# A change to a kernel

A Trainium2 kernel in Tile. Each change is traced through the code before it is run; then its result is given, and at the end why.

## The inputs

From the reference program:

~~~python
D_MODEL = 1024
BATCH = 1
SEQ = 2048
DEPTH = 1
DEC_BATCH = 8
DEC_SEQ = 16
PAST_LEN = 2048
CHUNK = 64
RET_HEADS = 4
RET_DK = 128
RET_DV = 128
RET_THETA = 10000.0
RET_W = RET_HEADS * RET_DV
SWA_HEADS = 8
SWA_KV_HEADS = 2
SWA_HD = 64
SWA_REP = SWA_HEADS // SWA_KV_HEADS
SWA_WINDOW = 128
SWA_NB = SWA_WINDOW // CHUNK
SWA_ROT_DIM = SWA_HD // 4
SWA_THETA = 500000.0
SWA_W = SWA_HEADS * SWA_HD
MIX_W = RET_W + SWA_W
D_FF = 4 * D_MODEL
PROJ_SPLITS = (RET_HEADS * RET_DK, RET_HEADS * RET_DK, RET_W, RET_W, SWA_W, SWA_KV_HEADS * SWA_HD, SWA_KV_HEADS * SWA_HD)
PROJ_OFFSETS = tuple(int(o) for o in np.cumsum(PROJ_SPLITS)[:-1])
PROJ_W = int(sum(PROJ_SPLITS))
ALPHA = (2.0 * DEPTH) ** 0.25
BETA = (8.0 * DEPTH) ** -0.25
LN_EPS = 1e-5
GN_EPS = 1e-5
NEG_INF = -1e30
kernel_name = "hybrid_retention_swa_streaming_step"
_drawn_inputs = setup_inputs
def setup_inputs(seed: int = 0) -> dict:
    key = jax.random.key(seed)
    ks = jax.random.split(key, 16)
    win = min(SWA_WINDOW, PAST_LEN)
    f32 = jnp.float32
    return {
        "x_prompt": jax.random.normal(ks[0], (BATCH, SEQ, D_MODEL), f32),
        "x_sample": jax.random.normal(ks[1], (DEC_BATCH, DEC_SEQ, D_MODEL), f32),
        "cache_swa_k": jax.random.normal(ks[2], (DEPTH, DEC_BATCH, win, SWA_KV_HEADS, SWA_HD), f32),
        "cache_swa_v": jax.random.normal(ks[3], (DEPTH, DEC_BATCH, win, SWA_KV_HEADS, SWA_HD), f32),
        "state_ret": 0.5 * jax.random.normal(ks[4], (DEPTH, DEC_BATCH, RET_HEADS, RET_DK, RET_DV), f32),
        "w_in": jax.random.normal(ks[5], (DEPTH, D_MODEL, PROJ_W), f32) * D_MODEL ** -0.5,
        "ret_gn_w": 1.0 + 0.02 * jax.random.normal(ks[6], (DEPTH, RET_W), f32),
        "swa_sinks": 0.5 * jax.random.normal(ks[7], (DEPTH, SWA_HEADS), f32),
        "w_out": jax.random.normal(ks[8], (DEPTH, MIX_W, D_MODEL), f32) * (MIX_W ** -0.5) * BETA,
        "ln1_w": 1.0 + 0.02 * jax.random.normal(ks[9], (DEPTH, D_MODEL), f32),
        "ln1_b": 0.02 * jax.random.normal(ks[10], (DEPTH, D_MODEL), f32),
        "w_up": jax.random.normal(ks[11], (DEPTH, D_MODEL, D_FF), f32) * D_MODEL ** -0.5,
        "w_down": jax.random.normal(ks[12], (DEPTH, D_FF, D_MODEL), f32) * (D_FF ** -0.5) * BETA,
        "ln2_w": 1.0 + 0.02 * jax.random.normal(ks[13], (DEPTH, D_MODEL), f32),
        "ln2_b": 0.02 * jax.random.normal(ks[14], (DEPTH, D_MODEL), f32),
    }
def setup_inputs(seed=0):
    import zlib
    import numpy as np
    out = dict(_drawn_inputs(seed))
    spreads = {}
    factors = {'ret_gn_w': 23.077,
     'swa_sinks': 64.0,
     'ln1_w': 2.733,
     'ln1_b': 2.766,
     'ln2_w': 7.536,
     'ln2_b': 7.888,
     'cache_swa_k': 2.799}
    for name, (base, spread) in spreads.items():
        noise = np.random.default_rng([zlib.crc32(name.encode()), seed]).standard_normal(out[name].shape)
        drawn = base * np.exp(spread * noise) if base else spread * noise
        out[name] = __import__('jax').numpy.asarray(drawn.astype(out[name].dtype))
    for name, factor in factors.items():
        out[name] = (out[name] * factor).astype(out[name].dtype)
    return out
~~~

## The kernel

This version passes the check below. Parts that the changes do not touch are left out, as marked.

~~~python
import math
from contextlib import ExitStack
import concourse.bass as bass
import concourse.tile as tile
from concourse import mybir
from concourse._compat import with_exitstack
F32 = mybir.dt.float32
F32R = mybir.dt.float32r
AF = mybir.ActivationFunctionType
ALU = mybir.AluOpType
AX = mybir.AxisListType
P = 128
DM = 1024
KT = 8
NT = 17
SAMPLE = 16
RH = 4
DK = 128
FB = 32
FG = 2
# ... lines 21 to 37 left out
class Sched:
    ALIEN, OWN = 0.2, 0.07
    def __init__(self):
        self.free = {"PE": 0.0, "ACT": 0.0, "DVE": 0.0, "POOL": 0.0, "SP": 0.0, "DMA": 0.0}
        self.wr, self.rd, self.fence = {}, {}, {}
        self.tasks, self.seq, self.clock, self.inside = [], 0, 0.0, False
    @property
    def now(self):
        return max(self.clock, self.free["PE"])
    @staticmethod
    def region(ap):
# ... lines 49 to 52 left out
        st = max(1, dims[0][0])
# ... lines 54 to 64 left out
    def ready(self, *aps, eng="PE"):
        out = 0.0
        for ap in aps:
            name, reg = self.region(ap)
            if name:
                out = max(out, self.latest(self.wr, name, reg, eng), self.fence.get(name, 0.0))
        return out
    def soon(self, *aps):
        return self.ready(*aps) + MARGIN
# ... lines 74 to 92 left out
    def run(self, eng, fn, outs, ins, cost):
        end = self.start_of(eng, outs, ins) + cost
        self.free[eng] = end
        self.note(eng, outs, ins, end)
        fn()
        return end
    def last(self, name):
        return max([t for tab in (self.wr, self.rd) for t, _ in tab.get(name, {}).values()] + [0.0])
    def add(self, gen):
        self.seq += 1
        t = [self.now, self.seq, gen, False]
        self.tasks.append(t)
        self.step(t)
        return t
# ... lines 107 to 114 left out
    def pump(self):
        while self.tasks:
            t = min(self.tasks, key=lambda t: (t[0], t[1]))
            if t[0] > self.now:
                return
            self.step(t)
    def until(self, cond):
        n = 0
        while not cond():
            t = min(self.tasks, key=lambda t: (t[0], t[1]))
            self.clock = max(self.clock, t[0])
            self.step(t)
            n += 1
            assert n < 20000, "the tasks wait for each other"
@with_exitstack
def tile_layer(ctx: ExitStack, tc: tile.TileContext, A: dict, O: dict):
# ... lines 131 to 143 stand in the diff
    tag_of = {}
    def room(tag, n=1):
        return live[tag] + n <= CAP[tag]
    def take(tag, shape, dt=F32):
        if not room(tag):
            assert not S.inside, f"no room in {tag}"
            S.until(lambda: room(tag))
        live[tag] += 1
        cnt[0] += 1
        t = (psp if tag in PS else sb).tile(shape, dt, tag=tag, bufs=CAP[tag], name=f"{tag}_{ph[0]}_{cnt[0]}")
        name = t.tensor.name if hasattr(t, "tensor") else t.name
        tag_of[name] = tag
        S.fence[name] = min(freed[tag])
        freed[tag].remove(S.fence[name])
        return t
    def drop(*tiles):
        for t in tiles:
            name = t.tensor.name if hasattr(t, "tensor") else t.name
            tag = tag_of.pop(name)
            live[tag] -= 1
            freed[tag].append(S.last(name) + S.ALIEN)
            for tab in (S.wr, S.rd):
                tab.pop(name, None)
    def wait_room(tag, n=1):
        while not room(tag, n):
            yield S.now + 0.3
    def tiny(n, tag="tiny"):
        cnt[0] += 1
        return sb.tile([P, n], F32, tag=tag, bufs=40 if tag == "tiny" else 6, name=f"{tag}_{ph[0]}_{cnt[0]}")
    def size(ap):
        n = 1
        for d in ap.shape[1:]:
            n *= d
# ... lines 177 to 186 stand in the diff
        kw = {"scale": scale}
        if bias is not None:
            kw["bias"] = bias
        if accum is not None:
            kw["accum_out"] = accum
        n = len(aps(scale, bias, accum))
        S.run("ACT", lambda: nc.scalar.activation(out, in_, func, **kw), aps(out, accum), aps(in_, scale, bias),
              0.06 + 0.83e-3 * size(out) + 0.09 * n)
    def acopy(out, in_):
        S.run("ACT", lambda: nc.scalar.copy(out, in_), [out], [in_], 0.06 + 0.83e-3 * size(out))
    def dcost(out):
        return 0.067 + 1.04e-3 * size(out)
    def vcopy(out, in_):
        S.run("DVE", lambda: nc.vector.tensor_copy(out, in_), [out], [in_], dcost(out))
# ... lines 201 to 205 left out
    def vtt(out, a, b, op):
        S.run("DVE", lambda: nc.vector.tensor_tensor(out, a, b, op), [out], [a, b], dcost(out))
    def gtt(out, a, b, op):
        S.run("POOL", lambda: nc.gpsimd.tensor_tensor(out, a, b, op), [out], [a, b], 0.13 + 2.3e-3 * size(out) + (0.2 if op == ALU.pow else 0.0))
    def vstt(out, a, sc, b, op0, op1):
        S.run("DVE", lambda: nc.vector.scalar_tensor_tensor(out, a, sc, b, op0, op1), [out], aps(a, sc, b), dcost(out))
# ... lines 212 to 214 left out
        S.run("DVE", fn, [out], aps(a, s1_, s2_), dcost(out))
    def vmax(out, in_):
        S.run("DVE", lambda: nc.vector.tensor_reduce(out, in_, AX.X, ALU.max), [out], [in_], dcost(in_))
# ... lines 218 to 225 left out
    def dma(out, in_):
        t = S.start_of("SP", [out], [in_])
        S.free["SP"] = t + 0.06
        on_chip = out if hasattr(out.tensor, "slot_key") else in_
        nbytes = on_chip.shape[0] * size(on_chip) * 4
        end = max(S.free["DMA"], t + 1.1) + nbytes / 359e3
        S.free["DMA"] = end
        S.note("DMA", [out], [in_], end + 1.0)
        nc.sync.dma_start(out=out, in_=in_)
    def split(h, l, src):
        acopy(h, src)
        hf = h.bitcast(F32)
        tv = S.start_of("DVE", [l], [src, hf]) + dcost(l)
        tg = S.start_of("POOL", [l], [src, hf]) + 0.13 + 2.3e-3 * size(l) + POOL_BIAS
        if src.tensor.name.startswith("raw") and tg < tv:
            gtt(l, src, hf, ALU.subtract)
        else:
            vtt(l, src, hf, ALU.subtract)
# ... lines 244 to 254 left out
    state = [cpool.tile([P, P], F32, name=f"state{h}") for h in range(RH)]
    at = [0] * RH
    def load_constants():
        dma(cst, A["cst"])
        dma(vec[:, 0:4], A["gnw"])
        dma(vec[:, 4:9], A["sink"])
# ... lines 261 to 300 stand in the diff
                sl = slice(i * DM // n, (i + 1) * DM // n)
                yield from idle()
# ... lines 303 to 316 stand in the diff
        for gi, b in xlist:
            w = P * len(GROUPS[gi][3 * b:3 * b + 3])
# ... lines 319 to 328 stand in the diff
                dma(r, src.rearrange("(p k t) -> p k t", p=P, k=2))
                xraws[gi, b, p] = r
                xissued.add((gi, b, p))
    def x_splitter():
        for gi, b in xlist:
            w = P * len(GROUPS[gi][3 * b:3 * b + 3])
            for p in range(4):
                while (gi, b, p) not in xraws:
# ... lines 337 to 353 stand in the diff
            vts(t, var, eps, None, ALU.add)
        else:
            vtt(t, var, eps, ALU.add)
        yield S.ready(t, eng="POOL")
        gtt(r, t, mhalf, ALU.pow)
        yield S.ready(r, eng="DVE") - 0.3
        return r
    def norm_task(zs, wt, bt, st):
        mv = tiny(2)
        bn_aggr(mv, st.rearrange("p (c x) -> p c x", c=2))
        r = yield from rstd_task(mv[:, 1:2], LN_EPS)
        w_ = [wt[:, 512 * i:512 * i + 512] for i in range(2)]
        b_ = [bt[:, 512 * i:512 * i + 512] for i in range(2)]
        t = max(S.start_of("ACT", [zs[0]], [zs[0], r]) + 0.7, S.free["POOL"]) + 2.7 + POOL_BIAS
        helped = t < S.start_of("DVE", [zs[0]], [r]) + 2.6
        if helped:
            nb = tiny(1)
            vstt(nb, mv[:, 0:1], -1.0, r, ALU.mult, ALU.mult)
            act(zs[0], zs[0], AF.Identity, scale=r, bias=nb)
        for i in range(helped, 2):
            vstt(zs[i], zs[i], mv[:, 0:1], w_[i], ALU.subtract, ALU.mult)
        for i in range(helped, 2):
            vstt(zs[i], zs[i], r, b_[i], ALU.mult, ALU.add)
        if helped:
            yield S.ready(zs[0], eng="POOL")
            gtt(zs[0], zs[0], w_[0], ALU.mult)
            gtt(zs[0], zs[0], b_[0], ALU.add)
    def load_ln(i):
        w, b = take("kvln", [P, DM]), take("kvln", [P, DM])
# ... lines 383 to 408 stand in the diff
            dma(O["swa_k_" + nm], krf)
            dma(O["swa_v_" + nm], vall[:, si, :])
        yield S.soon(krf)
# ... lines 412 to 418 stand in the diff
        yield from wait_room("u3")
        qs = take("u3", [P, 8, 64])
        qf = qs.rearrange("p h d -> p (h d)")
# ... lines 422 to 429 stand in the diff
        for j in range(4):
            transpose(tp[:, j, :], qf[:, P * j:P * j + P])
        drop(qs)
        nb = 8 if t == SAMPLE else 2
        copy(qT.rearrange("p (c j t) -> p c j t", c=nb, j=4), tp.rearrange("p j (c t) -> p c j t", c=nb))
        drop(tp)
    def swa_task(tiles, slot, sq_tasks, qTs, kTall, vall, mixs):
        gsl = [slice(0, 64), slice(64, 128)]
        for ti, t in enumerate(tiles):
            if t == SAMPLE:
                continue
            while not sq_tasks[ti] or not sq_tasks[ti][3]:
                yield S.now + 0.5
# ... lines 443 to 445 left out
            for c in range(2):
# ... lines 447 to 496 left out
                yield from wait_room("sw")
# ... lines 498 to 504 left out
    def swa_sample_task(ti, si, sq_tasks, qTs, kTall, vall, mix):
# ... lines 506 to 508 left out
        for hb in range(2):
            yield from wait_room("u3", 5)
            kt, cv, vn = take("u3", [P, 4, 144]), take("u3", [P, 4, P]), take("u3", [32, 4, P])
# ... lines 512 to 521 left out
            for pr in range(2):
# ... lines 523 to 559 left out
                yield from wait_room("sw")
# ... lines 561 to 566 left out
                for g in range(2):
                    gs = slice(64 * g, 64 * g + 64)
                    for i in range(2):
                        b = 4 * hb + 2 * pr + i
                        copy(mix[gs, :, 16 * b:16 * b + 16], ov[gs, i, 64 * g:64 * g + 64].rearrange("p (j t) -> p j t", j=4))
                drop(ov)
            drop(kt, cv, vn)
        drop(qT)
# ... lines 575 to 584 stand in the diff
        act(gt, ps[:, 384:512], AF.Tanh, scale=0.5)
        acopy(v, ps[:, 256:384])
# ... lines 587 to 593 stand in the diff
        yield S.soon(r)
        yield from wait_room("rt")
        bk = take("rt", [P, 4, P])
        transpose(bk[:, 0, :], q)
# ... lines 598 to 600 left out
        yield S.soon(qk)
        sp, op, kv = bk[:, 2, :], bk[:, 3, :], bk[:, 0, :]
        matmul(sp, qk[:, 1, :], qk[:, 0, :], True, True)
        vstt(sm, sp, cst[:, C_KS + col:C_KS + col + 1], btri if smp else tri, ALU.mult, ALU.mult)
        yield S.soon(sm)
        s = state[h]
        alone = t == 0
        if smp:
            matmul(op, sm, v, True, False)
            for hb in range(2):
                yield from wait_room("u3", 4)
# ... lines 612 to 620 left out
                yield from wait_room("sw")
# ... lines 622 to 631 left out
        else:
            while at[h] != t:
                yield S.now + 0.3
            matmul(op, sm, v, True, alone)
            if not alone:
                matmul(op, qk[:, 0, :], s, False, True)
            matmul(kv, k, vd, True, True)
# ... lines 639 to 642 left out
        if not smp:
            if alone:
                vcopy(s, kv)
            else:
# ... lines 647 to 672 stand in the diff
        for nh in (1, 0):
            yield S.ready(z[nh], eng="SP")
            dma(O["y"][t][:, 512 * nh:512 * nh + 512], z[nh])
            drop(z[nh])
    def mix_task(halves, box, last):
        for half in halves:
            yield from wait_room("u3", 2)
            a, b = take("u3", [P, 4, P], F32R), take("u3", [P, 4, P], F32R)
            split(a, b, half)
            if last:
# ... lines 683 to 704 stand in the diff
    ps = take("mm", [P, 512])
    for _ in range(WARM):
        matmul(ps, warm[:, 0:P], warm, True, True)
    drop(ps, warm)
    S.free["PE"] = 0.0
    S.add(x_splitter())
    S.add(weight_splitter())
    load_constants()
    for gi, tiles in enumerate(GROUPS):
        n = len(tiles)
        blocks = [tiles[i:i + 3] for i in range(0, n, 3)]
        goff = sum(len(g) for g in GROUPS[:gi])
        slot = {t: i + 1 for i, t in enumerate(sorted(tiles))}
        def proj(ti, keys, width, last_w, last_x):
# ... lines 719 to 736 stand in the diff
        if gi:
            acopy(kTall[:, 0:P], carry[:, 0, :])
# ... lines 739 to 755 stand in the diff
            kv_tasks.append(S.add(kv_task(tiles[ti], slot[tiles[ti]], proj(ti, keys, 256, ti == n - 1, False), kTall, vall)))
        ph[0] = f"{gi}sq"
        mixr = [None] * n
        mixs, qTs, sq_tasks = [None] * n, [None] * n, [None] * n
        keys = [(gi, "sq", p) for p in range(4)]
        swa = []
        for ti, t in enumerate(tiles):
            ps = proj(ti, keys, 512, ti == n - 1, False)
            if ti == 0:
                finish(*kv_tasks)
                if gi < len(GROUPS) - 1:
                    acopy(carry[:, 0, :], kTall[:, n * P:n * P + P])
                    acopy(carry[:, 1, :], vall[:, n, :])
            qTs[ti] = take("y", [P, 512])
            mixs[ti] = take("y", [P, 4, P])
            sq_tasks[ti] = S.add(sq_task(t, ps, qTs[ti]))
# ... lines 772 to 788 stand in the diff
            if h == 2 and SAMPLE in tiles:
                finish(*swa)
                ti = tiles.index(SAMPLE)
                swa.append(S.add(swa_sample_task(ti, slot[SAMPLE], sq_tasks, qTs, kTall, vall, mixs[ti])))
            for ti, t in enumerate(tiles):
                if h == RH - 1 and ti == n - 1:
                    finish(*swa)
                    stage_mix(units[0])
                ps = proj(ti, keys, 512, ti == n - 1, h == RH - 1 and (ti % 3 == 2 or ti == n - 1))
                if h == 0:
                    mixr[ti] = take("y", [P, 4, P])
                ret_tasks[h, ti] = S.add(ret_task(t, h, ps, rope[:, ti, :], mixr[ti]))
        ph[0] = f"{gi}out"
        finish(*swa)
# ... lines 803 to 809 stand in the diff
            nh, ti = u
            t = tiles[ti]
            if ui + 1 < len(units):
                stage_mix(units[ui + 1])
            finish(mts[u])
            ps = take("mm", [P, 512])
            for kt in range(KT):
                key = (gi, "out", nh, kt // 2)
                hw, lw_ = weight(key)
# ... lines 819 to 825 stand in the diff
            z[ti][nh] = take("y", [P, 512])
            vstt(z[ti][nh], xrs[u], ALPHA, ps, ALU.mult, ALU.add)
            drop(ps, xrs[u])
            if not nh:
# ... lines 830 to 869 stand in the diff
                    y = z[ti][nh]
                    if fs[0] == 0:
                        vstt(y, y, ALPHA, ps, ALU.mult, ALU.add)
                    else:
                        vtt(y, y, ps, ALU.add)
                    drop(ps)
                    if last:
# ... lines 877 to 901 stand in the diff
    import numpy as np
    f4 = np.float32
    c = np.zeros((P, C_ALL), np.float64)
    i = np.arange(P)
    for s in range(2):
        n = i % 16 if s else i
        L = 16 if s else P
        for h in range(RH):
# ... lines 910 to 926 left out
    rope = np.concatenate([np.cos(a), np.sin(a)], 1).reshape(NT, P, P)
    return c.astype(f4), rope[[t for g in GROUPS for t in g]].astype(f4)
def kernel(**inputs):
# ... lines 930 to 934 left out
    I = {k: np.asarray(v) for k, v in inputs.items()}
# ... lines 936 to 943 left out
    def pieces(w, per):
        r, c = w.shape
        return w.reshape(r // (per * P), per, P, c).transpose(0, 2, 1, 3).reshape(-1, P, per * c)
    wret = np.stack([pieces(np.concatenate([w_in[:, 512 * i + P * h:512 * i + P * h + P] for i in range(4)], 1), 2)
                     for h in range(RH)])
    wsq = pieces(w_in[:, 2048:2560].reshape(DM, 2, 4, 64).transpose(0, 2, 1, 3).reshape(DM, 512), 2)
    wskv = pieces(w_in[:, 2560:2816], 4)
    w_out = I["w_out"][0]
    w_out = np.concatenate([w_out[:512], w_out[512:].reshape(2, 4, 64, DM).transpose(1, 0, 2, 3).reshape(512, DM)], 0)
    wout = np.stack([pieces(w_out[:, 512 * i:512 * i + 512], 2) for i in range(2)])
    wup = I["w_up"][0].reshape(KT, P, FB, P).transpose(2, 1, 0, 3).reshape(FB, P, DM)
    sinks = I["swa_sinks"][0]
    sink = np.concatenate([np.repeat(sinks.reshape(4, 2).T, 64, axis=0), np.repeat(sinks, 16)[:, None]], 1)
    cst, rope = _constants()
# ... lines 958 to 968 left out
    feeds, A, O = {}, {}, {}
    for k, a in arrays.items():
        a = np.ascontiguousarray(a)
        feeds[f"in_{k}_dram"] = a
        A[k] = nc.dram_tensor(f"in_{k}_dram", a.shape, _mybir.dt.from_np(a.dtype), kind="ExternalInput").ap()
    for k, s in outs.items():
        O[k] = nc.dram_tensor(f"out_{k}_dram", s, _mybir.dt.float32, kind="ExternalOutput").ap()
# ... lines 976 to 978 left out
    R = {k: res[f"out_{k}_dram"] for k in outs}
# ... lines 980 to 984 left out
~~~

## The check

Each version is built for the chip and then run in the instruction-level simulator with its race detector on. The run must end, and the outputs must be finite and agree with the reference within bounds. A version can fail by a data race, a semaphore race, a deadlock, NaN or inf, wrong values, a read of memory that it has not written, or a refusal by the build. The simulator fills memory that was never written with NaN and refuses most reads of bytes that still belong to an earlier tile. Tile gives a tile its slot at its first write; tiles of one tag take their slots in the order in which the code first writes them, while other ready work may be reordered; a deadlock over slots is found when the kernel is built. The race detector takes semaphore waits and drains, with what follows from them, as order. Queue order serves between TensorE's matmuls and transposes, except in the row-tile case below; on another engine it does not order a compute instruction's write after an earlier compute instruction's read, whatever the distance. It also counts as data races, when nothing orders them, two engines on one PSUM bank and 32-partition quadrant, reads included; two matmuls from different row tiles of one tiling mode into one bank and quadrant; and two Pool instructions in which different Q7 cores both read or both write the same 16 partitions, the cores being counted from each operand's start partition. A wait on an engine's compute instruction covers its earlier compute instructions. Most reads of SBUF or PSUM bytes last written under another tensor's name are refused, padding included.

## Change 1, to the kernel above

~~~diff
--- before.py
+++ after.py
@@ -131,13 +131,13 @@
     nc = tc.nc
     cpool = ctx.enter_context(tc.tile_pool(name="cpool", bufs=1))
     sb = ctx.enter_context(tc.tile_pool(name="sb", bufs=1))
+    dpool = ctx.enter_context(tc.tile_pool(name="dpool", bufs=1, space=bass.MemoryType.DRAM))
     psp = ctx.enter_context(tc.tile_pool(name="psp", bufs=1, space=bass.MemoryType.PSUM))
     ctx.enter_context(tc.manual_schedule())
     S = Sched()
     cnt = [0]
     ph = [""]
-    CAP = {"xT": 4, "w": 15, "raw": 5, "y": 17, "u3": 8, "s1": 6, "s05": 10, "kvln": 2, "xr": 2, "rope": 1,
-           "mm": 2, "rt": 2, "sw": 4}
+    CAP = {"xT": 14, "w": 10, "raw": 4, "y": 19, "u3": 8, "st": 2, "kvln": 2, "mm": 2, "rt": 2, "sw": 4}
     PS = ("mm", "rt", "sw")
     live = {k: 0 for k in CAP}
     freed = {k: [0.0] * n for k, n in CAP.items()}
@@ -177,10 +177,11 @@
         return n
     def aps(*xs):
         return [x for x in xs if x is not None and not isinstance(x, (int, float))]
-    def matmul(out, lhsT, rhs, start, stop):
+    def matmul(out, lhsT, rhs, start, stop, again=False):
         n = size(rhs)
-        cost = max(0.110, n * 0.4167e-3 + 0.003) if rhs.dtype == F32R else max(0.214, n * 1.67e-3)
-        S.run("PE", lambda: nc.tensor.matmul(out, lhsT, rhs, start=start, stop=stop), [out], [lhsT, rhs], cost)
+        cost = max(0.110, n * 0.4167e-3 + 0.0135) if rhs.dtype == F32R else max(0.214, n * 1.67e-3)
+        S.run("PE", lambda: nc.tensor.matmul(out, lhsT, rhs, start=start, stop=stop, skip_group_check=again),
+              [out], [lhsT, rhs], cost)
     def transpose(out, in_):
         S.run("PE", lambda: nc.tensor.transpose(out, in_, ident), [out], [in_], 0.110)
     def act(out, in_, func, scale=1.0, bias=None, accum=None):
@@ -261,40 +262,60 @@
         nc.gpsimd.memset(mhalf, -0.5)
         nc.gpsimd.tensor_scalar_mul(gnh, vec[:, 0:4], 0.5)
         nc.gpsimd.tensor_scalar_mul(nsink, sink, -1.0)
-    NG = FB // FG
+    NF = FB // FG
+    LEFT = ("11", "S3", "S2", "S1", "12", "S4", "22")
+    kept = [[dpool.tile([P, DM], F32, name=f"kept_{j}_{i}") for i in range(7)] for j in range(NF)]
+    def left_order(j, made):
+        if j == 0:
+            chain = ("S3", "S1", "S2", "S4") if made else ("S3", "S2", "S1", "S4")
+            return [(0, "11"), (0, "12"), (1, "11"), (1, "12")] + [(0, o) for o in chain] + \
+                   [(1, o) for o in chain] + [(0, "22"), (1, "22")]
+        return [(j, o) for o in (("11", "S3", "S1", "S2", "12", "S4", "22") if made else LEFT)]
     wseq = []
     for gi in range(len(GROUPS)):
-        wseq += [((gi, "kv", p), A["wskv"][p]) for p in range(2)]
-        wseq += [((gi, "sq", p), A["wsq"][p]) for p in range(4)]
-        wseq += [((gi, "ret", h, p), A["wret"][h, p]) for h in range(RH) for p in range(4)]
-        wseq += [((gi, "out", nh, p), A["wout"][nh, p]) for nh in range(2) for p in range(4)]
-        up_ = [[((gi, "up", f), A["wup"][f]) for f in range(fg * FG, fg * FG + FG)] for fg in range(NG)]
-        dn_ = [[((gi, "dn", f), A["wdn"][f]) for f in range(fg * FG, fg * FG + FG)] for fg in range(NG)]
+        wseq += [("raw", (gi, "kv", p), A["wskv"][p]) for p in range(2)]
+        wseq += [("raw", (gi, "sq", p), A["wsq"][p]) for p in range(4)]
+        wseq += [("raw", (gi, "ret", h, p), A["wret"][h, p]) for h in range(RH) for p in range(4)]
+        wseq += [("raw", (gi, "out", nh, p), A["wout"][nh, p]) for nh in range(2) for p in range(4)]
+        up_ = {}
+        for j in [0] + list(range(2, NF)):
+            fs = range(4) if j == 0 else range(2 * j, 2 * j + 2)
+            up_[j] = [("up", (gi, "up", f), A["wup"][f]) for f in fs] if gi == 0 else []
+            up_[j] += [("op", (gi, "op") + jo, None) for jo in left_order(j, gi == 0)]
+        dn_ = [[("raw", (gi, "dn", f), A["wdn"][f]) for f in range(fg * FG, fg * FG + FG)] for fg in range(NF)]
         wseq += up_[0]
-        for fg in range(NG - 2):
-            wseq += up_[fg + 1] + dn_[fg]
-        wseq += up_[NG - 1] + dn_[NG - 2] + dn_[NG - 1]
+        for j in range(2, NF):
+            wseq += dn_[j - 2] + up_[j]
+        wseq += dn_[NF - 2] + dn_[NF - 1]
     raws, pieces = {}, {}
     def weight_loader():
-        for key, src in wseq:
+        for kind, key, src in wseq:
             if key[1:] == ("sq", 0):
                 while not all((key[0], b, 3) in xissued for b in range((len(GROUPS[key[0]]) + 2) // 3)):
                     yield S.now + 0.3
-            yield from wait_room("raw", 3)
+            if kind == "op":
+                continue
+            yield from wait_room("raw", 1 if kind == "up" else 2)
             r = take("raw", [P, DM])
-            if key == wseq[0][0]:
+            if key == wseq[0][1]:
                 dma(r[:, 0:512], src[:, 0:512])
                 dma(r[:, 512:1024], src[:, 512:1024])
             else:
                 dma(r, src)
             raws[key] = r
     def weight_splitter():
-        for key, src in wseq:
+        temps = {}
+        for kind, key, src in wseq:
+            if kind == "up":
+                continue
+            if kind == "op":
+                yield from left_operand(key, temps)
+                continue
             while key not in raws:
                 yield S.now + 0.3
             yield from wait_room("w", 2)
             r = raws.pop(key)
-            yield S.ready(r[:, 0:512] if key == wseq[0][0] else r, eng="ACT")
+            yield S.ready(r[:, 0:512] if key == wseq[0][1] else r, eng="ACT")
             h, l = take("w", [P, DM], F32R), take("w", [P, DM], F32R)
             n = 2 if key[1] in ("ret", "sq", "kv", "out") else 1
             for i in range(n):
@@ -303,14 +324,61 @@
                 split(h[:, sl], l[:, sl], r[:, sl])
             drop(r)
             pieces[key] = (h, l)
+    def left_operand(key, temps):
+        gi, _, j, o = key
+        if gi:
+            yield from wait_room("w")
+            w = take("w", [P, DM], F32R)
+            dma(w.bitcast(F32), kept[j][LEFT.index(o)])
+            pieces[key] = (w[:, 0:512], w[:, 512:1024])
+            owner[key] = w
+            return
+        while (0, "up", 2 * j) not in raws or (0, "up", 2 * j + 1) not in raws:
+            yield S.now + 0.3
+        r0, r1 = raws[0, "up", 2 * j], raws[0, "up", 2 * j + 1]
+        a = {"11": r0[:, 0:512], "12": r0[:, 512:1024], "21": r1[:, 0:512], "22": r1[:, 512:1024]}
+        yield S.ready(r0, r1, eng="DVE")
+        if o in ("S3", "S1"):
+            while not room("st"):
+                yield S.now + 0.3
+            temps[o] = take("st", [P, 512])
+        yield from idle()
+        if o == "S3":
+            vtt(temps[o], a["11"], a["21"], ALU.subtract)
+        elif o == "S1":
+            vtt(temps[o], a["21"], a["22"], ALU.add)
+        elif o == "S2":
+            vtt(temps["S1"], temps["S1"], a["11"], ALU.subtract)
+        elif o == "S4":
+            vtt(temps["S1"], a["12"], temps["S1"], ALU.subtract)
+        src = a.get(o) or temps["S3" if o == "S3" else "S1"]
+        yield from wait_room("w")
+        w = take("w", [P, DM], F32R)
+        yield S.ready(src, eng="ACT")
+        split(w[:, 0:512], w[:, 512:1024], src)
+        if o == "S3":
+            drop(temps.pop("S3"))
+        if o == "S4":
+            drop(temps.pop("S1"))
+        if o == "22":
+            drop(raws.pop((0, "up", 2 * j)), raws.pop((0, "up", 2 * j + 1)))
+        yield S.ready(w, eng="SP") - 0.3
+        dma(kept[j][LEFT.index(o)], w.bitcast(F32))
+        pieces[key] = (w[:, 0:512], w[:, 512:1024])
+        owner[key] = w
     def idle(eng="DVE", slack=SLACK):
         while S.free[eng] > S.now + slack:
             yield S.now + 0.2
     def weight(key):
         S.until(lambda: key in pieces)
         return pieces[key]
+    owner = {}
     def done_with(key):
-        drop(*pieces.pop(key))
+        p = pieces.pop(key)
+        if key in owner:
+            drop(owner.pop(key))
+        else:
+            drop(*p)
     xraws, xblocks, xcount, xissued = {}, {}, {}, set()
     xlist = [(gi, b) for gi, tiles in enumerate(GROUPS) for b in range((len(tiles) + 2) // 3)]
     def x_loader():
@@ -319,10 +387,11 @@
             off = (sum(len(g) for g in GROUPS[:gi]) + 3 * b) * P * DM
             while open_x[0] < gi:
                 yield S.now + 0.3
-            yield from wait_room("xT", 2)
-            xblocks[gi, b] = (take("xT", [P, KT, 384], F32R), take("xT", [P, KT, 384], F32R))
             xcount[gi, b] = 0
             for p in range(4):
+                if p % 2 == 0:
+                    yield from wait_room("xT", 2)
+                    xblocks[gi, b, p // 2] = (take("xT", [P, 4, 384], F32R), take("xT", [P, 4, 384], F32R))
                 yield from wait_room("raw")
                 r = take("raw", [P, 2, w])
                 src = A["xt"][off + 2 * P * w * p:off + 2 * P * w * (p + 1)]
@@ -337,17 +406,25 @@
                     yield S.now + 0.3
                 r = xraws.pop((gi, b, p))
                 yield S.ready(r, eng="ACT")
-                h, l = xblocks[gi, b]
+                h, l = xblocks[gi, b, p // 2]
+                k = 2 * (p % 2)
                 yield from idle()
-                split(h[:, 2 * p:2 * p + 2, 0:w], l[:, 2 * p:2 * p + 2, 0:w], r)
+                split(h[:, k:k + 2, 0:w], l[:, k:k + 2, 0:w], r)
                 drop(r)
                 xcount[gi, b] = p + 1
+    def x_at(gi, b, kt, sl):
+        S.until(lambda: xcount.get((gi, b), -1) > kt // 2)
+        h, l = xblocks[gi, b, kt // 4]
+        return h[:, kt % 4, sl], l[:, kt % 4, sl]
+    def x_drop(gi, b):
+        for kk in range(2):
+            drop(*xblocks.pop((gi, b, kk)))
     open_x = [0]
-    def mm3(ps, lh, ll, rh, rl, first, last):
+    def mm3(ps, lh, ll, rh, rl, first, last, again=False):
         S.pump()
-        matmul(ps, lh, rh, first, False)
-        matmul(ps, lh, rl, False, False)
-        matmul(ps, ll, rh, False, last)
+        matmul(ps, lh, rh, first, False, again)
+        matmul(ps, lh, rl, False, False, again)
+        matmul(ps, ll, rh, False, last, again)
     def rstd_task(var, eps):
         t, r = tiny(1), tiny(1)
         if isinstance(eps, float):
@@ -383,26 +460,26 @@
         dma(w, A["ln"][2 * i].partition_broadcast(P))
         dma(b, A["ln"][2 * i + 1].partition_broadcast(P))
         return w, b
-    def rope_small(x, nh, t):
+    def rope_small(x, nh, t, ab):
         c = cst[:, C_RS + 16 * t:C_RS + 16 * t + 8]
         s = cst[:, C_RS + 16 * t + 8:C_RS + 16 * t + 16]
         xv = x[:, :, 0:16].rearrange("p h (u f) -> p h u f", u=2)
-        a, b = take("s05", [P, nh, 2, 8]), take("s05", [P, nh, 2, 8])
+        a = ab[:, 0:16 * nh].rearrange("p (h u f) -> p h u f", u=2, f=8)
+        b = ab[:, 16 * nh:32 * nh].rearrange("p (h u f) -> p h u f", u=2, f=8)
         vtt(a, xv, c.unsqueeze(1).unsqueeze(1).broadcast_to([P, nh, 2, 8]), ALU.mult)
         vtt(b, xv, s.unsqueeze(1).unsqueeze(1).broadcast_to([P, nh, 2, 8]), ALU.mult)
         vtt(xv[:, :, 0, :], a[:, :, 0, :], b[:, :, 1, :], ALU.subtract)
         vtt(xv[:, :, 1, :], a[:, :, 1, :], b[:, :, 0, :], ALU.add)
-        drop(a, b)
     def kv_task(t, si, ps, kTall, vall):
-        yield from wait_room("s05", 3)
-        kr = take("s05", [P, 2, 64])
-        krf = kr.rearrange("p g d -> p (g d)")
+        yield from wait_room("xT")
+        kb = take("xT", [P, 256])
+        krf = kb[:, 0:P]
+        kr = krf.rearrange("p (g d) -> p g d", g=2)
         acopy(krf, ps[:, 0:P])
         acopy(vall[:, si, :], ps[:, P:2 * P])
         drop(ps)
         yield S.ready(krf, eng="DVE")
-        yield from wait_room("s05", 2)
-        rope_small(kr, 2, t)
+        rope_small(kr, 2, t, kb[:, P:2 * P])
         if t >= NT - 2:
             nm = "p" if t == NT - 2 else "s"
             yield S.ready(krf, eng="SP")
@@ -412,7 +489,7 @@
         yield from wait_room("rt")
         tp = take("rt", [P, P])
         transpose(tp, krf)
-        drop(kr)
+        drop(kb)
         copy(kTall[:, (si) * P:(si + 1) * P], tp)
         drop(tp)
     def sq_task(t, ps, qT):
@@ -422,8 +499,10 @@
         act(qf, ps, AF.Copy, scale=0.125)
         drop(ps)
         yield S.ready(qf, eng="DVE")
-        yield from wait_room("s05", 2)
-        rope_small(qs, 8, t)
+        yield from wait_room("xT")
+        qb = take("xT", [P, 256])
+        rope_small(qs, 8, t, qb)
+        drop(qb)
         yield S.soon(qf)
         yield from wait_room("rt")
         tp = take("rt", [P, 4, P])
@@ -575,10 +654,10 @@
     def ret_task(t, h, ps, rope_t, mix):
         smp = t == SAMPLE
         col = h + (4 if smp else 0)
-        while not (room("s1", 3) and room("s05", 4)):
-            yield S.now + 0.3
-        r, a, b = [take("s1", [P, 2, 2, 64]) for _ in range(3)]
-        v, gt, vd, sm = [take("s05", [P, P]) for _ in range(4)]
+        yield from wait_room("xT")
+        bundle = take("xT", [P, 1280])
+        r, a, b = [bundle[:, 256 * i:256 * i + 256].rearrange("p (x u f) -> p x u f", x=2, u=2) for i in range(3)]
+        v, gt, vd, sm = [bundle[:, 768 + P * i:768 + P * i + P] for i in range(4)]
         pq = ps[:, 0:256].rearrange("p (x u f) -> p x u f", x=2, u=2)
         vtt(a, pq, rope_t[:, 0:64].unsqueeze(1).unsqueeze(1).broadcast_to([P, 2, 2, 64]), ALU.mult)
         vtt(b, pq, rope_t[:, 64:128].unsqueeze(1).unsqueeze(1).broadcast_to([P, 2, 2, 64]), ALU.mult)
@@ -587,7 +666,7 @@
         vtt(r[:, :, 0, :], a[:, :, 0, :], b[:, :, 1, :], ALU.subtract)
         vtt(r[:, :, 1, :], a[:, :, 1, :], b[:, :, 0, :], ALU.add)
         vstt(gt, gt, 1.0, ps[:, 384:512], ALU.add, ALU.mult)
-        drop(ps, b)
+        drop(ps)
         q = r[:, 0].rearrange("p u f -> p (u f)")
         k = r[:, 1].rearrange("p u f -> p (u f)")
         act(vd, v, AF.Copy, scale=cst[:, C_VS + col:C_VS + col + 1])
@@ -647,26 +726,64 @@
                 vstt(s, s, gamma_pow(h, P), kv, ALU.mult, ALU.add)
             if t == NT - 2:
                 dma(O["ret_p"][h], s)
-        drop(r, a, v, vd)
         rs = yield from rstd_task(mv[:, 1:2], cst[:, C_E2 + col:C_E2 + col + 1])
         vstt(sm, op, mv[:, 0:1], gt, ALU.subtract, ALU.mult)
         vts(sm, sm, rs, None, ALU.mult)
-        drop(gt)
         yield S.soon(sm)
         transpose(bk[:, 1, :], sm)
-        drop(sm)
+        drop(bundle)
         act(mix[:, h, :], bk[:, 1, :], AF.Copy, scale=gnh[:, h:h + 1])
         drop(bk)
-    def ln1_task(z, wt, bt, dst_h, dst_l, st):
+    def ln1_task(ti, n, z, wt, bt, st, R, made, part):
         yield from norm_task(z, wt, bt, st)
-        for i in range(2):
-            yield S.soon(z[i])
+        odd = ti == n - 1 and n % 2
+        roles = ((0, 0, 64), (1, 64, 128)) if odd else ((ti % 2, 0, P),)
+        o = P * (ti // 2)
+        w = 64 if odd else P
+        for kk in range(2):
+            yield S.soon(z[kk])
             yield from wait_room("sw")
             tp = take("sw", [P, 4, P])
             for j in range(4):
-                transpose(tp[:, j, :], z[i][:, P * j:P * j + P])
-            dh, dl = dst_h[:, 4 * i:4 * i + 4, :], dst_l[:, 4 * i:4 * i + 4, :]
-            split(dh, dl, tp)
+                transpose(tp[:, j, :], z[kk][:, P * j:P * j + P])
+            for role, c0, c1 in roles:
+                x = tp[:, :, c0:c1]
+                def put(name, src):
+                    h, l = R[name]
+                    split(h[:, :, o:o + w], l[:, :, o:o + w], src)
+                key = ti // 2
+                if role == 0:
+                    yield from wait_room("y")
+                    t = take("y", [P, 4, w])
+                    acopy(t, x)
+                    put("11" if kk == 0 else "21", x)
+                    part[key, kk] = t
+                    made.add((key, 0, kk))
+                elif kk == 0:
+                    while (key, 0, 0) not in made:
+                        yield S.now + 0.3
+                    t1 = part[key, 0]
+                    vtt(t1, x, t1, ALU.subtract)
+                    yield from wait_room("y")
+                    t3 = take("y", [P, 4, w])
+                    acopy(t3, x)
+                    put("T1", t1)
+                    part[key, 2] = t3
+                else:
+                    while (key, 0, 1) not in made:
+                        yield S.now + 0.3
+                    t1, t4, t3 = part[key, 0], part[key, 1], part[key, 2]
+                    vtt(t3, x, t3, ALU.subtract)
+                    vtt(t1, x, t1, ALU.subtract)
+                    put("22", x)
+                    put("T3", t3)
+                    drop(t3)
+                    yield S.now
+                    put("T2", t1)
+                    vtt(t4, t4, t1, ALU.subtract)
+                    put("T4", t4)
+                    drop(t1, t4)
+                    made.add((key, 1))
             drop(tp)
     def ln2_task(t, z, wt, bt, st):
         yield from norm_task(z, wt, bt, st)
@@ -683,22 +800,44 @@
                 drop(half)
             box.append((a, b))
             yield S.now
-    def swish_task(ps, hh, hl):
-        yield from wait_room("xr")
-        n = size(ps)
-        sq = take("xr", [P, n])
-        act(sq, ps, AF.Relu)
+    def square_split(c, parts):
+        vstt(c, c, 0.0, c, ALU.max, ALU.mult)
+        yield S.ready(c, eng="ACT")
+        for sl, hh, hl in parts:
+            acopy(hh, c[:, sl])
+        yield S.ready(hh, eng="DVE")
+        for sl, hh, hl in parts:
+            vtt(hl, c[:, sl], hh.bitcast(F32), ALU.subtract)
+        drop(c)
+    def keep_task(ps, w, box):
+        yield S.ready(ps, eng="ACT")
+        while not box and not room("y"):
+            yield S.now + 0.3
+        c = take("y", [P, w])
+        acopy(c, ps)
+        box.append(c)
+    def add_task(box, ps, last, parts):
+        yield S.ready(ps, eng="DVE")
+        while not box:
+            yield S.now + 0.1
+        c = box[0]
+        vtt(c, c, ps, ALU.add)
+        if last:
+            drop(ps)
+        box.append(True)
+        yield S.now
+        yield from square_split(c, parts)
+    def direct_task(ps, w, parts):
+        yield S.ready(ps, eng="ACT")
+        yield from wait_room("y")
+        c = take("y", [P, w])
+        act(c, ps, AF.Relu)
         drop(ps)
-        yield S.ready(sq, eng="DVE")
-        vtt(sq, sq, sq, ALU.mult)
-        yield S.ready(sq, eng="ACT")
-        acopy(hh, sq)
-        yield S.ready(hh, eng="DVE")
-        vtt(hl, sq, hh.bitcast(F32), ALU.subtract)
-        drop(sq)
+        yield S.ready(c, eng="DVE")
+        yield from square_split(c, parts)
     def finish(*tasks):
         S.until(lambda: all(t[3] for t in tasks))
-    warm = take("xr", [P, 512])
+    warm = take("y", [P, 512])
     S.run("DVE", lambda: nc.vector.memset(warm, 0.0), [warm], [], 0.3)
     S.add(weight_loader())
     S.add(x_loader())
@@ -719,18 +858,15 @@
             per = DM // width
             ps = take("mm", [P, width])
             b, o = ti // 3, (ti % 3) * P
-            S.until(lambda: (gi, b) in xblocks)
-            xh, xl = xblocks[gi, b]
             for kt in range(KT):
                 hw, lw = weight(keys[kt // per])
-                S.until(lambda: xcount[gi, b] > kt // 2)
+                xh, xl = x_at(gi, b, kt, slice(o, o + P))
                 c = (kt % per) * width
-                mm3(ps, xh[:, kt, o:o + P], xl[:, kt, o:o + P], hw[:, c:c + width], lw[:, c:c + width],
-                    kt == 0, kt == KT - 1)
+                mm3(ps, xh, xl, hw[:, c:c + width], lw[:, c:c + width], kt == 0, kt == KT - 1)
                 if last_w and kt % per == per - 1:
                     done_with(keys[kt // per])
             if last_x:
-                drop(xh, xl)
+                x_drop(gi, b)
             return ps
         ph[0] = f"{gi}kv"
         kTall, vall = take("kvln", [P, 7 * P]), take("kvln", [P, 7, P])
@@ -739,17 +875,14 @@
             acopy(vall[:, 0, :], carry[:, 1, :])
         keys = [(gi, "kv", p) for p in range(2)]
         pss = [take("sw", [P, 256]) for _ in range(3)]
-        S.until(lambda: (gi, 0) in xblocks)
-        xh, xl = xblocks[gi, 0]
         kv_tasks = []
         for p in range(4):
             for ti in range(3):
                 hw, lw = weight(keys[p // 2])
-                S.until(lambda: xcount[gi, 0] > p)
                 for kt in (2 * p, 2 * p + 1):
-                    o, c = ti * P, (kt % 4) * 256
-                    mm3(pss[ti], xh[:, kt, o:o + P], xl[:, kt, o:o + P], hw[:, c:c + 256], lw[:, c:c + 256],
-                        kt == 0, kt == KT - 1)
+                    xh, xl = x_at(gi, 0, kt, slice(ti * P, ti * P + P))
+                    c = (kt % 4) * 256
+                    mm3(pss[ti], xh, xl, hw[:, c:c + 256], lw[:, c:c + 256], kt == 0, kt == KT - 1)
                 if p == 3:
                     kv_tasks.append(S.add(kv_task(tiles[ti], slot[tiles[ti]], pss[ti], kTall, vall)))
         for ti in range(3, n):
@@ -772,17 +905,18 @@
             if ti == 0:
                 swa = [S.add(swa_task(tiles, slot, sq_tasks, qTs, kTall, vall, mixs))]
         ph[0] = f"{gi}ret"
-        rope = take("rope", [P, 6, P])
+        rope = take("xT", [P, 6, P])
         dma(rope[:, 0:n, :], A["rope"][goff:goff + n].rearrange("t p c -> p t c"))
         ret_tasks = {}
-        units = [(nh, ti) for nh in range(2) for ti in range(n)]
+        firsts = [ti for ti in range(n) if ti % 2 == 0]
+        units = [(nh, ti) for nh in range(2) for ti in firsts + [ti for ti in range(n) if ti % 2]]
         boxes, mts, xrs = {}, {}, {}
         def stage_mix(u):
             nh, ti = u
             finish(*[ret_tasks[h, ti] for h in range(RH)])
             boxes[u] = []
             mts[u] = S.add(mix_task((mixr[ti], mixs[ti]), boxes[u], nh == 1))
-            xrs[u] = take("xr", [P, 512])
+            xrs[u] = take("y", [P, 512])
             dma(xrs[u], A["xn"][tiles[ti]][:, 512 * nh:512 * nh + 512])
         for h in range(RH):
             keys = [(gi, "ret", h, p) for p in range(4)]
@@ -803,7 +937,7 @@
         drop(kTall, vall)
         z = [[None, None] for _ in range(n)]
         lw, lb = load_ln(0)
-        xH2 = [take("xT", [P, KT, 384], F32R) for _ in range(2 * len(blocks))]
+        R, made, part = {}, set(), {}
         ln_tasks = [None] * n
         stats = [None] * n
         for ui, u in enumerate(units):
@@ -819,7 +953,7 @@
                 mh, ml = boxes[u][kt // 4]
                 o = (kt % 2) * 512
                 mm3(ps, mh[:, kt % 4, :], ml[:, kt % 4, :], hw[:, o:o + 512], lw_[:, o:o + 512], kt == 0, kt == KT - 1)
-                if ti == n - 1 and kt % 2:
+                if ti == units[-1][1] and kt % 2:
                     done_with(key)
                 if kt % 4 == 3:
                     drop(mh, ml)
@@ -830,40 +964,92 @@
                 stats[ti] = cpool.tile([P, 12], F32, tag=f"st{ti}", bufs=1, name=f"st_{gi}_{ti}")
             bn_stats(stats[ti][:, 6 * nh:6 * nh + 6], z[ti][nh])
             if nh:
-                b, o = ti // 3, (ti % 3) * P
-                ln_tasks[ti] = S.add(ln1_task(z[ti], lw, lb, xH2[2 * b][:, :, o:o + P], xH2[2 * b + 1][:, :, o:o + P],
-                                               stats[ti]))
-        drop(rope)
+                if ui == n:
+                    drop(rope)
+                    for name in ("11", "21", "T1", "22", "T3", "T2", "T4"):
+                        R[name] = (take("xT", [P, 4, 384], F32R), take("xT", [P, 4, 384], F32R))
+                ln_tasks[ti] = S.add(ln1_task(ti, n, z[ti], lw, lb, stats[ti], R, made, part))
         ph[0] = f"{gi}mlp"
-        hT, sw_tasks = {}, {}
-        def up(f, b):
-            if f not in hT:
-                hT[f] = (take("u3", [P, 768], F32R), take("u3", [P, 768], F32R))
-            if f < 2 * FG:
-                finish(*ln_tasks[3 * b:3 * b + 3])
-            wh, wl = weight((gi, "up", f))
-            hh, hl = hT[f]
-            wd = P * len(blocks[b])
-            ps = take("sw", [P, wd])
-            for kt in range(KT):
-                xh, xl = xH2[2 * b][:, kt, 0:wd], xH2[2 * b + 1][:, kt, 0:wd]
-                mm3(ps, wh[:, P * kt:P * kt + P], wl[:, P * kt:P * kt + P], xh, xl, kt == 0, kt == KT - 1)
-            if b == len(blocks) - 1:
-                done_with((gi, "up", f))
-            if f == FB - 1:
-                drop(xH2[2 * b], xH2[2 * b + 1])
-            sl = slice(384 * b, 384 * b + wd)
-            sw_tasks[f, b] = S.add(swish_task(ps, hh[:, sl], hl[:, sl]))
-        def down(fs, last):
+        W = P * n // 2
+        hT, up_tasks, ln2_tasks = {}, {}, []
+        RIGHT = {"11": "11", "12": "21", "S4": "22", "22": "T4", "S1": "T1", "S2": "T2", "S3": "T3"}
+        def product(j, o, ps, first):
+            key = (gi, "op", j, o)
+            wh, wl = weight(key)
+            xh, xl = R[RIGHT[o]]
+            for kt in range(4):
+                mm3(ps[:, 0:W], wh[:, P * kt:P * kt + P], wl[:, P * kt:P * kt + P], xh[:, kt, 0:W], xl[:, kt, 0:W],
+                    first and kt == 0, kt == 3, True)
+            done_with(key)
+            if j == NF - 1:
+                drop(xh, xl)
+        def bank():
+            S.until(lambda: room("mm") or room("rt"))
+            return take("mm" if room("mm") else "rt", [P, 512])
+        def up_unit(j, a, b):
+            def half(u, v):
+                for f in (2 * j, 2 * j + 1):
+                    if f not in hT:
+                        hT[f] = (take("u3", [P, 2 * W], F32R), take("u3", [P, 2 * W], F32R))
+                hh, hl = hT[2 * j + u]
+                cuts = ((0, W - 64, W + 64), (W - 64, W, W)) if v and n % 2 else ((0, W, v * W),)
+                return [(slice(a, b), hh[:, o:o + b - a], hl[:, o:o + b - a]) for a, b, o in cuts]
+            s1, s2, s4 = [], [], []
+            tasks = up_tasks[j] = []
+            def add(gen):
+                tasks.append(S.add(gen))
+                return tasks[-1]
+            def right(name):
+                i = 0 if name in ("11", "21") else 1
+                if i == 0:
+                    S.until(lambda: all((c, 0, name == "21") in made for c in range((n + 1) // 2)))
+                else:
+                    S.until(lambda: all((c, 1) in made for c in range((n + 1) // 2)))
+            def go(o, ps, first):
+                if j < 2:
+                    right(RIGHT[o])
+                product(j, o, ps, first)
+            go("11", a, True)
+            t1 = add(keep_task(a[:, 0:W], W, s1))
+            if j < 2:
+                yield
+                go("12", b, True)
+                add(add_task(s1, b[:, 0:W], True, half(0, 0)))
+                yield
+            d = take("sw", [P, 512])
+            go("S3", d, True)
+            yield
+            finish(t1)
+            go("S2", a, False)
+            t2 = add(keep_task(a[:, 0:W], W, s2))
+            yield
+            finish(t2)
+            go("S1", a, False)
+            t4 = add(keep_task(a[:, 0:W], W, s4))
+            add(add_task(s4, d[:, 0:W], False, half(1, 1)))
+            if j >= 2:
+                b = take("sw", [P, 512])
+                go("12", b, True)
+                add(add_task(s1, b[:, 0:W], True, half(0, 0)))
+            yield
+            finish(t4)
+            go("S4", a, False)
+            add(direct_task(a[:, 0:W], W, half(0, 1)))
+            S.until(lambda: len(s4) > 1)
+            go("22", d, False)
+            add(add_task(s2, d[:, 0:W], True, half(1, 0)))
+        def h_at(f, ti):
+            o = P * (ti // 2) + (ti % 2) * (W + 64 * (n % 2))
+            return [t[:, o:o + P] for t in hT[f]]
+        def downs(fs, last):
             for ti, t in enumerate(tiles):
                 for nh in range(2):
-                    ps = take("mm" if nh else "rt", [P, 512])
+                    ps = bank()
                     for i, f in enumerate(fs):
-                        finish(sw_tasks[f, ti // 3])
-                        (hh, hl), (dh, dl) = hT[f], weight((gi, "dn", f))
-                        ts = slice(P * ti, P * ti + P)
+                        finish(*up_tasks[f // 2])
+                        (hh, hl), (dh, dl) = h_at(f, ti), weight((gi, "dn", f))
                         ns = slice(512 * nh, 512 * nh + 512)
-                        mm3(ps, hh[:, ts], hl[:, ts], dh[:, ns], dl[:, ns], i == 0, i == len(fs) - 1)
+                        mm3(ps, hh, hl, dh[:, ns], dl[:, ns], i == 0, i == len(fs) - 1)
                         if ti == n - 1 and nh:
                             done_with((gi, "dn", f))
                             drop(*hT.pop(f))
@@ -877,25 +1063,33 @@
                         if not nh:
                             st = tiny(12, "tiny12")
                         bn_stats(st[:, 6 * nh:6 * nh + 6], y)
-                if last:
-                    ln2_tasks.append(S.add(ln2_task(t, z[ti], lw, lb, st)))
-        ln2_tasks = []
-        for b in range(len(blocks)):
-            for f in range(2 * FG):
-                up(f, b)
+                    if last and nh:
+                        ln2_tasks.append(S.add(ln2_task(t, z[ti], lw, lb, st)))
+                    yield
+        def drain(*gens):
+            for g in gens:
+                for _ in g:
+                    pass
+        u0, u1 = up_unit(0, take("sw", [P, 512]), bank()), up_unit(1, bank(), bank())
+        for u in (u0, u0, u1, u1):
+            next(u)
+        for u in (u0, u0, u1, u1, u0, u1):
+            next(u)
+        drain(u0, u1)
+        finish(*ln_tasks)
         drop(lw, lb)
-        for fg in range(NG - 2):
-            if fg:
-                for f in range((fg + 1) * FG, (fg + 2) * FG):
-                    for b in range(len(blocks)):
-                        up(f, b)
-            down(range(fg * FG, fg * FG + FG), False)
-        lw, lb = load_ln(1)
-        open_x[0] = gi + 1
-        for f in range((NG - 1) * FG, NG * FG):
-            for b in range(len(blocks)):
-                up(f, b)
-        down(range((NG - 2) * FG, NG * FG), True)
+        for j in range(2, NF):
+            if j == NF - 1:
+                lw, lb = load_ln(1)
+                open_x[0] = gi + 1
+            dn = downs((2 * j - 4, 2 * j - 3), False)
+            u = up_unit(j, take("sw", [P, 512]), None)
+            for _ in range(2 * n - 1):
+                next(dn)
+            for _ in range(2):
+                next(u)
+            drain(dn, u)
+        drain(downs(range(2 * NF - 4, 2 * NF), True))
         finish(*ln2_tasks)
         drop(lw, lb)
 def _constants():
~~~

### Trace

1. The hunks in order.
- Pools: DRAM pool added; `xT` 14 smaller slots, `w` 10, `raw` 4, `y` 19, new `st`; `s1`, `s05`, `xr`, `rope` removed.
- `matmul`: gains `skip_group_check`.
- Weights: seven operands per pair of up blocks, made for `gi == 0`, stored in `kept`, and reloaded for later groups.
- x blocks split into two K halves.
- `rope_small`, `kv_task`, `sq_task`, `ret_task`: scratch becomes views of `xT` tiles.
- `ln1_task`: builds seven right operands.
- `swish_task` replaced by keep, add and direct tasks.
- `proj`, kv loop, unit order, `up_unit`, `downs` and the driver loop rewritten.

2. Is the algebra right? Raw block f holds K half 0 in columns 0:512, so "11" and "12" are the halves of f=2j, "21" and "22" those of 2j+1. The code makes S3=A11-A21, S1=A21+A22, S2=S1-A11, S4=A12-S2. On the right T1=B12-B11, T3=B22-B12, T2=B22-T1, and `vtt(t4, t4, t1, ALU.subtract)` gives B21-T2. Bank `a` runs P1, +S2T2, +S1T1, +S4B22, which ends as C12. `s1`+A12B21 is C11. `s4`+S3T3 is C22. `s2`+S3T3+A22(B21-T2) is C21. All four equal the 2x2 product, sign of T4 included.

3. Are columns placed consistently? For n=6, W=384: even tiles fill 0..384, odd tiles 384..768, and `h_at(f,1)` gives 384. For n=5, W=320: the last tile's left half sits at 256..320. The cut `(W - 64, W, W)` puts its right half at 320..384, and columns 0..256 of the odd half go to 384. `h_at` gives ti=4 at 256, ti=1 at 384, ti=3 at 512. They agree.

4. Could a PSUM partial sum be read too late or its bits lost? `a` starts with `first and kt == 0` and is never restarted. The Trainium skill's PSUM page says a matmul without `first_mm` adds where the bit is set and that a synchronised read mid-group is allowed. S2 is written only after `finish(t1)`, S1 after `finish(t2)`, S4 after `finish(t4)`; "22" into `d` waits for `len(s4) > 1`, appended after the vector read is emitted. Each live tile has its own bank, so no start flag reaches another group. W is at most 384 fp32, inside one bank.

5. PSUM slots: mm 2, rt 2, sw 4 make eight banks. The opening units take one sw and three of mm/rt, then two sw for `d`. While u0 waits in `right("T3")`, two sw remain for `ln1_task`. The evens are complete by then, since "12" waited for B21, so an odd tile holding `tp` can finish. For j>=2, `a`, `d`, `b` use three sw. No stall.

6. Generator counts: for j<2 there are five yields (11, 12, S3, S2, S1), and the driver calls `next` five times each before `drain`. For j>=2 there are three, called twice. `downs` yields 2n times, 2n-1 before the unit. `next` never meets an exhausted generator.

7. u3: eight slots, four per pair. At j=2, pairs 0 and 1 fill all eight. The unit's first `half` call comes after its third yield is reached, but `drain(dn, u)` finishes `dn` first and drops pair 0. The final `downs` holds pairs 14 and 15, eight slots.

8. w and raw: ops of j=0 need `raw` f 0..3, which is exactly four, and "up" waits for one slot at a time. They drop at "22". In w for j>=2, four dn slots plus 11, S3, S1, S2 make eight of ten, enough to reach the S2 product. In the opening the order 11,12,11,12, S3,S1,S2,S4 is consumed as it goes. `st` holds at most S3 and S1, dropped at their last splits. The unit asks S2 before S1, and both fit.

9. y, the tightest tag. At the end of the nh=0 pass: z 5, mix 12, xr 2 make 19 and z needs one more; the staged last `mix_task` drops a half, and its u3 slots are free by then. At ui=9 (n=6): z 9, xr 2, one mix pair 2, and up to six `part` tiles give 19, with z wanting a twentieth. Could nothing free one? The odd ln1 tasks do not yet exist, so if all six parts were taken, the build would stop.

10. Timing of step 9. The last part belongs to even tile 4, whose task is added at the end of ui=8. Unit 9 lasts 24 x 0.2268 = 5.4 µs of model time. The task first needs the z add and `bn_stats` (1.2 µs), the pow chain (near 1 µs) and the norm passes (up to 2.4 µs); the mix split (1.2) and the earlier tile's two puts (1.2) share DVE. Its second half thus falls after unit 9, leaving at most 18 or so at the z take. At ui=10 the last pair is dropped: z 10, xr 2, parts 6 make 18, or 19 while tile 1's task holds its `t3`; that task then drops t3, t1 and t4, so z fits. It remains possible but not shown.

11. xT: R needs 14 slots at `ui == n`. By then every ret task has finished (each unit was staged with `finish`), x blocks were dropped by `x_drop`, and `drop(rope)` precedes the takes. In the ret phase 8 x tiles, rope and five bundles fit. A bundle is 5120 bytes in a 6144-byte slot; its views are disjoint, and all read parts are written (`sm` by `vstt` before use). `drop(bundle)` follows the last transpose. `open_x` is raised only at the last pair, whose products drop R.

12. `kept`: names are distinct for 16 x 7 tiles, written in group 0 for every j (j=1 inside `left_order(0)`), and read under the same name in later groups, so Tile orders the read after the write. `w.bitcast(F32)` keeps the DMA free of a cast, which the DMA page reserves for GpSimd queues. The values stored are already split, so the reload is bit-identical.

13. Operand rules: `vtt(t1, x, t1)` has one PSUM input; `split` sends only `raw` sources to Pool, and new `st` and `y` sources go to DVE; `vstt(c, c, 0.0, c, ALU.max, ALU.mult)` is relu squared. The in-place T2 update comes after the split that reads T1, and the splits of T1, T2 and T4 come after the updates that make them, in program order that Tile tracks.

14. Space. Old tags: 49152+61440+20480+34816+24576+6144+5120+8192+4096+3072 = 216,988 is a slip; the sum is 217,088. New: 86016+40960+16384+38912+24576+4096+8192 = 219,136. Growth is 2,048 bytes. The constants pool is in omitted lines, so the total cannot be formed; the growth is small.

15. Weighing. No certain fault follows. The riskiest new access is the reuse of bank `a` across four products, closed by `finish(t1)`, `finish(t2)` and `finish(t4)`. The leftover risks are slot exhaustion in `y` around ui=9 and the SBUF total. The forecast is a pass.

Verdict before the run: it passes the check (chance of passing: 73 in 100).

### Result

The version passed the check.

## Why change 1 passed

A near version was refused by the build:

~~~text
AssertionError: matmul output free dimension mismatch: expected 384 (rhs free dimension), but got 512
  line 424, in mm3: matmul(ps, lh, rh, first, False)
  line 183, in matmul: S.run("PE", lambda: nc.tensor.matmul(out, lhsT, rhs, start=start, stop=stop), [out], [lhsT, rhs], cost)
  line 97, in run: fn()
  line 183, in <lambda>: S.run("PE", lambda: nc.tensor.matmul(out, lhsT, rhs, start=start, stop=stop), [out], [lhsT, rhs], cost)
~~~

From that version to this one (the hunks that bear on the fault; 11 others are left out):

~~~diff
--- before.py
+++ after.py
@@ -971,11 +974,11 @@
         hT, up_tasks, ln2_tasks = {}, {}, []
         RIGHT = {"11": "11", "12": "21", "S4": "22", "22": "T4", "S1": "T1", "S2": "T2", "S3": "T3"}
-        def product(j, o, ps, first, last):
+        def product(j, o, ps, first):
             key = (gi, "op", j, o)
             wh, wl = weight(key)
             xh, xl = R[RIGHT[o]]
             for kt in range(4):
-                mm3(ps, wh[:, P * kt:P * kt + P], wl[:, P * kt:P * kt + P], xh[:, kt, 0:W], xl[:, kt, 0:W],
-                    first and kt == 0, last and kt == 3)
+                mm3(ps[:, 0:W], wh[:, P * kt:P * kt + P], wl[:, P * kt:P * kt + P], xh[:, kt, 0:W], xl[:, kt, 0:W],
+                    first and kt == 0, kt == 3, True)
             done_with(key)
             if j == NF - 1:
~~~

The easiest place to break is the shape of the up-projection matmuls. `up_unit` hands `product` banks such as `take("sw", [P, 512])`, 512 columns wide, while the right operands are cut to `xh[:, kt, 0:W]` with `W = P * n // 2`. With six tiles W is 128 × 6 / 2 = 384. The line that keeps it right is `mm3(ps[:, 0:W], ...)`: output and moving operand then both have W columns. The readers use the same cut, for instance `keep_task(a[:, 0:W], W, s1)`.

The near version passed the bare `ps`. Its message, "expected 384 (rhs free dimension), but got 512", is raised while building through `mm3`'s first `matmul(ps, lh, rh, first, False)`. The numbers point to that call. The rule comes from the message: outside the DoubleRow modes, a matmul's output must have as many free elements as its rhs.

Once the shape fits, four products gather in bank `a` with only the first one starting. The waits `finish(t1)`, `finish(t2)` and `finish(t4)` put each partial read ahead of the next product. The PSUM page allows a synchronised read in mid-group. What the group check would say without the `True` passed for `again` is not run.

On a chip. No chip run of this version is shown, and a pass in the simulator leaves that open.

The trace in hindsight. Steps 2 to 4 carried the forecast: algebra, columns and the waits on bank `a`. The cut `ps[:, 0:W]` against the rhs width was never set out; step 4 says only "W is at most 384 fp32, inside one bank", so the real risk was closed in part.

Step 7 is false in "comes after its third yield is reached": for j >= 2, `half(1, 1)` is called after the second yield and before the third. The conclusion holds, because the driver calls `next(u)` twice and `drain(dn, u)` then finishes `dn` first.

Step 10 rested on estimated times; the pass settles its `y` doubt for this schedule. Step 14's new total, 219,136, and growth, 2,048, recount correctly; the omitted constants left the limit open, and the pass settles it.

To carry over. When matmul operands are narrowed to a computed width inside fixed-size PSUM tiles, compare the output slice's free size with the rhs slice's at each call, using the real tile count.
